# A change to a kernel

A Trainium2 kernel in raw Bass. Each change is traced through the code before it is run; then its result is given, and at the end why.

## The inputs

From the reference program:

~~~python
D_MODEL = 1024
BATCH = 1
SEQ = 256
DEPTH = 2
GRID_W = 64
CTX_LEN = 256
N_MIXERS = 4
Q_BLOCK = 128
ROPE_BASE = 10000.0
EPS = 1e-6
ADA_CHUNKS = 6
RET_HEADS = 4
RET_DK = D_MODEL // RET_HEADS
RET_DV = 2 * RET_DK
RET_CHUNK = 128
DIFF_HEADS = 8
DIFF_DH = D_MODEL // (2 * DIFF_HEADS)
DIFF_DV = 2 * DIFF_DH
NA_HEADS = 16
NA_DH = D_MODEL // NA_HEADS
NA_WIN_H = 8
NA_WIN_W = 16
MLA_HEADS = 16
MLA_Q_RANK = 256
MLA_KV_RANK = 128
MLA_NOPE = 64
MLA_ROPE = 32
MLA_V = 64
MLA_QK = MLA_NOPE + MLA_ROPE
FFN_HIDDEN = -(-8 * D_MODEL // (3 * 256)) * 256
N_MIXERS_2 = 2
D_FF = 4 * D_MODEL
CONV_WIDTH = 31
CONV_DIM = D_MODEL
MLSTM_INNER = 2 * D_MODEL
MLSTM_HEADS = 4
MLSTM_HEAD_DIM = MLSTM_INNER // MLSTM_HEADS
QKV_CONV_WIDTH = 5
CHUNK = 128
N_A = (DEPTH + 1) // 2
N_B = DEPTH // 2
ALPHA = (2 * DEPTH) ** 0.25
BETA = (8 * DEPTH) ** -0.25
LN_EPS = 1e-5
_drawn_inputs = setup_inputs
def setup_inputs(seed=0):
    out = dict(first_inputs(seed))
    for name, value in second_inputs(seed + 1).items():
        if name != "x":
            out[name + "_2"] = value
    return out
def setup_inputs(seed=0):
    import zlib
    import numpy as np
    out = dict(_drawn_inputs(seed))
    spreads = {}
    factors = {'ret_norm_g': 8.0,
     'diff_q_norm_g': 8.0,
     'diff_k_norm_g': 8.0,
     'diff_lambda': 8.0,
     'diff_subln_g': 24.052,
     'ada_b_2': 2.995,
     'conv_b_pw1_2': 8.0,
     'conv_b_dw_2': 8.0,
     'conv_ln_g_2': 35.719,
     'conv_ln_b_2': 41.824,
     'conv_b_pw2_2': 22.635,
     'ml_b_conv_2': 8.0,
     'ml_b_o_2': 26.115,
     'ml_gn_g_2': 28.546,
     'ml_skip_2': 28.586}
    for name, (base, spread) in spreads.items():
        noise = np.random.default_rng([zlib.crc32(name.encode()), seed]).standard_normal(out[name].shape)
        drawn = base * np.exp(spread * noise) if base else spread * noise
        out[name] = __import__('jax').numpy.asarray(drawn.astype(out[name].dtype))
    for name, factor in factors.items():
        out[name] = (out[name] * factor).astype(out[name].dtype)
    return out
~~~

## The kernel

This version passes the check below. Parts that the changes do not touch are left out, as marked.

~~~python
import math
from contextlib import ExitStack
import numpy as np
import concourse.bass as bass
from concourse import mybir
P = 128
D = 1024
LAT = 256
CTX = 256
TOK = LAT + CTX
DC = D // P
GRID_W = 64
RET_HEADS, RET_DK, RET_DV = 4, 256, 512
DIFF_HEADS, DIFF_DH, DIFF_DV = 8, 64, 128
FFN = 2816
FFN_C = FFN // P
MLP_HALF_C = 16
CONV_W, CONV_ROWS = 31, LAT // GRID_W
# ... lines 19 to 21 left out
CONV_OUT = CONV_IN - 2 * CONV_PAD
CONV_CTX = CONV_ROWS * ROW_PADDED
ML_INNER, ML_HEADS, ML_DH, ML_TAPS = 2048, 4, 512, 5
MLC = ML_INNER // P
ML_IN = LAT + CTX + 2 * (ML_TAPS - 1)
ML_OUT = ML_IN - (ML_TAPS - 1)
ML_CTX = LAT + ML_TAPS - 1
# ... lines 29 to 31 left out
ADA_TILES = 48
PHASES = [("ret_qk", 16), ("ret_v", 16), ("ret_g", 16), ("ret_out", 16), ("ffn0_in", 44), ("ffn0_out", 22),
          ("diff_qk", 16), ("diff_v", 8), ("diff_out", 8), ("ffn1_in", 44), ("ffn1_out", 22),
          ("pw1", 16), ("pw2", 8),
          ("mlp0a_in", 16), ("mlp0a_out", 16), ("mlp0b_in", 16), ("mlp0b_out", 16),
          ("up_x", 16), ("up_z", 16), ("ml_v", 32), ("ml_o", 64), ("ml_q", 32), ("ml_k", 32), ("down", 16),
          ("mlp1a_in", 16), ("mlp1a_out", 16), ("mlp1b_in", 16), ("mlp1b_out", 16)]
FIRST = {}
_n = 0
for _name, _count in PHASES:
    FIRST[_name] = _n
    _n += _count
N_TILES = _n
# ... lines 45 to 52 stand in the diff
_n = 0
for _name, _count in VEC_LAYOUT:
# ... lines 55 to 61 stand in the diff
    ACT = mybir.ActivationFunctionType
    ALU = mybir.AluOpType
    AX = mybir.AxisListType
    MUL, ADD, SUB, MAX, MIN = ALU.mult, ALU.add, ALU.subtract, ALU.max, ALU.min
    ctx = ExitStack()
    with ctx:
        base = (nc.sbuf_base + 31) // 32 * 32
        def at(name, shape, offset, dt=F32):
            return nc.alloc_sbuf_tensor_at(name, shape, dt, offset=base + offset)
        K = 1024
        RAW = at("w_raw", [P, SLOTS, 1024], 0)
# ... lines 73 to 75 left out
        H_AT, ARENA, TMP_AT, CONST_AT = 64 * K, 96 * K, 192 * K, 202 * K
        HHI = at("h_hi", [P, DC, TOK], H_AT, F32R)
        HLO = at("h_lo", [P, DC, TOK], H_AT + 16 * K, F32R)
        TMP = at("tmp", [P, 2560], TMP_AT)
        IDENT = at("ident", [P, P], CONST_AT)
        ONES = at("ones", [P, P], CONST_AT + 512)
# ... lines 82 to 87 stand in the diff
        ROPE = at("ret_rope", [P, 2, 2, LAT], ARENA + 64 * K)
        DECAY_E = at("ret_dist", [P, 6, 512], H_AT)
# ... lines 90 to 92 left out
        RSTAT = at("ret_stat", [P, 32], H_AT + 30 * K)
        LG = at("log_gamma", [P, 8], H_AT + 30 * K + 256)
        YHI = at("ret_y_hi", [P, 16, TOK], ARENA, F32R)
# ... lines 96 to 101 stand in the diff
        DO = at("diff_o", [P, 8, LAT], ARENA + 40 * K)
# ... lines 103 to 115 left out
        DCOL = at("diff_col", [P, 64], ARENA + 88 * K)
        CIN = at("conv_in", [P, 8, CONV_IN], ARENA)
        CACC = at("conv_acc", [P, 2, CONV_OUT], ARENA + 24 * K)
# ... lines 119 to 121 left out
        XMHI = at("xm_hi", [P, MLC, TOK], ARENA, F32R)
        XMLO = at("xm_lo", [P, MLC, TOK], ARENA + 32 * K, F32R)
# ... lines 124 to 126 left out
        MOG = at("ml_o_grp", [P, 2, 2, 1024], ARENA + 80 * K)
# ... lines 128 to 133 stand in the diff
        ROWS = at("ml_rows", [4, 16, 512], ARENA + 32 * K)
# ... lines 135 to 137 left out
        MO2 = at("ml_o2", [P, 2, 4096], H_AT)
# ... lines 139 to 145 stand in the diff
        GN_STATS, GN_AGGR = TMP[:, COLS_AT + 64:COLS_AT + 112], TMP[:, COLS_AT + 112:COLS_AT + 128]
        GN_VAR, GN_RSTD = TMP[:, COLS_AT + 128:COLS_AT + 136], TMP[:, COLS_AT + 136:COLS_AT + 144]
        GN_NMR = TMP[:, COLS_AT + 144:COLS_AT + 152]
# ... lines 149 to 154 stand in the diff
        def S(name):
            if name not in sems:
# ... lines 157 to 163 stand in the diff
            a = layer * 2 * ADA_TILES + (chunk * DC + c) * 2 + stream
# ... lines 165 to 167 left out
            return STREAMS[:T // LAT]
# ... lines 169 to 175 stand in the diff
                with eng.Fori(0, n) as i:
                    for s in range(body):
                        f(i * body + s, i, s)
            else:
                for s in range(n * body):
                    f(s, 0, s)
            for s in range(total - n * body):
                f(n * body + s, n, s)
        class Chain:
            def __init__(self, eng, sem):
                self.eng, self.sem, self.at = eng, sem, 0
            def __call__(self, ins):
                self.at = self.at + 1
                ins.then_inc(self.sem, 1)
                self.eng.wait_ge(self.sem, self.at)
# ... lines 191 to 212 stand in the diff
        @block.gpsimd
        def _(pool):
            pool.dma_start(VECS[:, :], vecs_d).then_inc(S("vecs_in"), 16)
            pool.dma_start(X[:, :, :], x_t).then_inc(S("x_in"), 16)
# ... lines 217 to 225 left out
            pool.wait_ge(S("tile_done"), FIRST["ret_g"] + COUNT["ret_g"])
# ... lines 227 to 229 left out
            pool.wait_ge(S("tile_done"), FIRST["ffn0_out"] + COUNT["ffn0_out"])
# ... lines 231 to 239 left out
            pool.wait_ge(S("tile_done"), FIRST["ffn1_out"] + COUNT["ffn1_out"])
# ... lines 241 to 251 left out
            for g in range(4):
                pool.wait_ge(S("o_done"), 4 * (g + 1))
                pool.dma_start(o_spill[:, :, 1024 * g:1024 * (g + 1)], MOG[:, g % 2, :, :])\
                    .then_inc(S(f"o_spilled{g % 2}"), 16)
# ... lines 256 to 269 stand in the diff
            mm = nc.tensor.matmul
# ... lines 271 to 289 left out
                    last.then_inc(S("tile_done"), 1)
                tiles(pe, COUNT[ph], body, tile)
            def gemm_cols(ph, T, hi, lo, ready, ready_base):
                g0, n = FIRST[ph], COUNT[ph]
                for k in range(n):
                    slot = (g0 + k) % SLOTS
                    pe.wait_ge(S("w_lo_done"), g0 + k + 1)
                    pe.wait_ge(S(ready), ready_base + k + 1)
                    for o in range(DC):
                        last = split_mm(PS[o][:, 0:T], w(slot, o * P, P), (hi[:, k, 0:T], lo[:, k, 0:T]),
                                        k == 0, k == n - 1)
                        if k == n - 1 and o < DC - 1:
                            last.then_inc(S("bank_done"), 1)
                    last.then_inc(S("tile_done"), 1)
# ... lines 304 to 317 left out
                    last.then_inc(S("tile_done"), 1)
# ... lines 319 to 323 left out
            def feature_sums(z, T, ready, ready_base, bank):
                for c in range(DC):
# ... lines 326 to 345 stand in the diff
# ... lines 346 to 387 left out
            def ffn(layer, T, q, m, xbase, in_free):
# ... lines 389 to 391 left out
# ... lines 392 to 398 stand in the diff
            pe.wait_ge(S("var_done"), 3)
            pe.wait_ge(S("diff_tab_in"), 32)
            g0 = FIRST["diff_qk"]
# ... lines 402 to 413 left out
                    last.then_inc(S("tile_done"), 1)
# ... lines 415 to 535 left out
                    last.then_inc(S("tile_done"), 1)
# ... lines 537 to 558 left out
            for d in range(2):
                for j in range(6):
                    row = ROWS[0:4, 12 + d, j * P:(j + 1) * P] if j < 4 else \
                        ROWS[0:4, 14 + d, (j - 4) * P:(j - 3) * P]
# ... lines 563 to 569 stand in the diff
                    if n >= 2:
                        pe.wait_ge(S("rb_copy"), n - 1)
                    mm(PS[5 + n % 2][:, 0:LAT], ROWS[0:4, 10, h * P:(h + 1) * P], ROWS[0:4, 14 + d, LAT:2 * LAT],
# ... lines 573 to 579 stand in the diff
# ... lines 580 to 612 left out
        def _(act):
            def f(out, in_, func, **kw):
                return nc.scalar.activation(out, in_, func, **kw)
# ... lines 616 to 619 left out
                    act.wait_ge(S("tile_done"), n - LOOKAHEAD)
                f(WHI[:, slot, :], RAW[:, slot, :], ACT.Copy).then_inc(S("w_hi_done"), 1)
            def hi_ahead(ph, t, s):
                n0 = FIRST[ph] + LOOKAHEAD
                hi(t + n0, (n0 + s) % SLOTS, first=isinstance(t, int) and t + n0 < SLOTS)
            def weights_only(ph):
                tiles(act, COUNT[ph], SLOTS, lambda t, i, s: hi_ahead(ph, t, s))
# ... lines 627 to 634 left out
            def h_hi(m, T):
                for c in range(DC):
                    act.wait_ge(S("raw_done"), m * DC + c + 1)
                    f(HHI[:, c, 0:T], tmp(c % 2, T), ACT.Copy).then_inc(S("h_hi_done"), 1)
            def log_sigmoid(q, a, e, u, l):
                act.wait_ge(S("ls_abs"), q + 1)
                f(e, a, ACT.Exp, scale=-1.0).then_inc(S("ls_exp"), 1)
# ... lines 642 to 648 stand in the diff
# ... lines 649 to 660 left out
                act.wait_ge(S("tile_done"), t + (FIRST["ret_g"] + 1))
# ... lines 662 to 683 left out
            for c in range(16):
                f(YHI[:, c, :], RG[:, c, :], ACT.Copy).then_inc(S("ret_y_hi_done"), 1)
            weights_only("ret_out")
            def ffn(layer, T, q, m, x0):
# ... lines 688 to 693 stand in the diff
                    if s % 2 == 0:
                        act.wait_ge(S("tile_done"), t + (FIRST[ph] + 1))
                        act.wait_ge(S(f"ffn{layer}_g_free"), p + 3)
# ... lines 697 to 703 stand in the diff
# ... lines 704 to 757 left out
                    act.wait_ge(S("tile_done"), FIRST["pw1"] + t + 1)
# ... lines 759 to 783 left out
                        act.wait_ge(S("tile_done"), t + (FIRST[ph] + 1))
# ... lines 785 to 795 left out
                act.wait_ge(S("tile_done"), t + (FIRST["up_x"] + 1))
# ... lines 797 to 800 left out
                act.wait_ge(S("tile_done"), t + (FIRST["up_z"] + 1))
# ... lines 802 to 804 left out
            for c in range(MLC):
                act.wait_ge(S("vt_tr"), c + 1)
# ... lines 807 to 827 stand in the diff
            for n in range(8):
                act.wait_ge(S("rb_mm"), n + 1)
                f(X[:, n, LAT:TOK], PS[5 + n % 2][:, 0:LAT], ACT.Copy).then_inc(S("rb_copy"), 1)
# ... lines 831 to 854 left out
        def _(dve):
# ... lines 856 to 858 left out
            def lo(n, slot):
                dve.wait_ge(S("w_hi_done"), n + 1)
                V.tensor_tensor(WLO[:, slot, :], RAW[:, slot, :], WHI[:, slot, :].bitcast(F32), SUB)\
                    .then_inc(S("w_lo_done"), 1)
# ... lines 863 to 870 stand in the diff
                    dve.wait_ge(S("bank_done"), banks[0])
                else:
                    dve.wait_ge(S("tile_done"), FIRST[ph] + tiles_in)
# ... lines 874 to 914 left out
            def log_sigmoid(q, x, a, e, u, l, t1, out):
# ... lines 916 to 924 left out
# ... lines 925 to 947 stand in the diff
            dve.wait_ge(S("rope_in"), 16)
            rot = tmp(4, LAT)
            for t in range(16):
                lo_ahead("ret_qk", t, t)
                dve.wait_ge(S("tile_done"), FIRST["ret_qk"] + t + 1)
# ... lines 953 to 957 left out
# ... lines 958 to 970 stand in the diff
                V.tensor_scalar(RG[:, t, :], RG[:, t, :], VECS[:, bass.ds(t + VEC["ret_norm_g"], 1)], None, MUL)\
# ... lines 972 to 977 left out
            for h in range(RET_HEADS):
# ... lines 979 to 1004 left out
                for t in range(4):
                    dve.wait_ge(S("on_t_done"), 4 * h + t + 1)
                    y = RG[:, 4 * h:4 * h + 4, t * P:(t + 1) * P]
                    V.tensor_tensor(y, PS[7][:, :].rearrange("p (f n) -> p f n", f=4), y, MUL)\
                        .then_inc(S("ret_y_done"), 1)
            dve.wait_ge(S("ret_y_done"), 16)
            for c in range(16):
# ... lines 1012 to 1025 stand in the diff
                        dve.wait_ge(S("tile_done"), t + (FIRST[ph] + 1))
# ... lines 1027 to 1038 stand in the diff
            modulate(2, TOK, 1, 0, True)
            dve.wait_ge(S("diff_tab_in"), 32)
            for t in range(16 + 3):
# ... lines 1042 to 1044 left out
                    dve.wait_ge(S("tile_done"), FIRST["diff_qk"] + t + 1)
# ... lines 1046 to 1066 left out
                if 0 <= u < 16:
                    dst = DK[:, u, 0:LAT] if u < 8 else DQ[:, u - 8, :]
                    dve.wait_ge(S("dqk_rot"), u + 1)
                    V.tensor_tensor(DRT[:, :], PS[6 + u % 2][:, 0:LAT], D_SIN, MUL)
# ... lines 1071 to 1078 stand in the diff
            own(V.tensor_tensor(DLAM[:, 0:64], DLAM[:, 0:64], DLAM[:, 64:128], MUL))
# ... lines 1080 to 1113 left out
                    V.tensor_copy(DO[:, h, :], PS[6 + h % 2][:, 0:LAT]).then_inc(S("d_ocopy"), 1)
            for h in range(DIFF_HEADS + 1):
# ... lines 1116 to 1122 left out
                if 0 <= g:
                    dve.wait_ge(S("do_std"), g + 1)
# ... lines 1125 to 1131 stand in the diff
            modulate(4, TOK, 2, 0, False, alpha=TOK)
# ... lines 1133 to 1138 left out
                dve.wait_ge(S("tile_done"), FIRST["pw1"] + t + 1)
# ... lines 1140 to 1181 left out
            def mlp(j, T, q, m, ln, x0):
                layer = 2 + j
                norm_x(ln, q, T, "ln1_g", "ln1_b", j)
                modulate(m, T, layer, 3, False, alpha=T)
                for n, half in enumerate("ab"):
# ... lines 1187 to 1192 stand in the diff
                        dve.wait_ge(S("m_sq_done"), t + (done + 1))
# ... lines 1194 to 1201 stand in the diff
# ... lines 1202 to 1215 left out
            GT = tmp(4)[0:16, :]
            def gate_add(n, mms):
                dve.wait_ge(S("gate_mm"), mms)
                if n == 0:
                    ins = V.tensor_scalar(GT, PS[0][0:16, :], vec("b_gate")[0:16, :], None, ADD)
                else:
                    ins = V.tensor_tensor(GT, PS[0][0:16, :], GT, ADD)
                ins.then_inc(S("gate_acc"), 1)
# ... lines 1224 to 1232 stand in the diff
                    bank_ready("ml_o", n, 4, 16 * (g + 1))
# ... lines 1234 to 1263 stand in the diff
                    bank_ready("ml_q", o, 8, MLC * (grp + 1))
# ... lines 1265 to 1271 stand in the diff
# ... lines 1272 to 1309 left out
            for h in range(ML_HEADS):
# ... lines 1311 to 1327 left out
                for d in range(2):
                    for t in range(2):
# ... lines 1330 to 1336 left out
# ... lines 1337 to 1343 stand in the diff
                own(V.tensor_tensor(MH[:, 0, t, :], MH[:, 0, t, :], MH[:, 1, t, :], ADD))
# ... lines 1345 to 1348 left out
            V.tensor_scalar(GN_VAR, GN_AGGR[:, 1:16:2], LN_EPS, None, ADD).then_inc(S("gn_var"), 1)
# ... lines 1350 to 1356 stand in the diff
# ... lines 1357 to 1381 left out
    consts = np.stack([ident, ones, tri_f, tri_b])
# ... lines 1383 to 1402 left out
def _rows(w):
    n = w.shape[1] // P
    return w.reshape(DC, P, n, P).transpose(2, 1, 0, 3).reshape(n, P, 1024)
def _pairs(a, b):
    return np.stack([a, b], axis=1).reshape(-1, P, 1024)
# ... lines 1408 to 1410 left out
def _chunks(v):
    return v.reshape(-1, P).T
def kernel(**inputs):
# ... lines 1414 to 1423 left out
    ret, diff, pw1 = a["ret_w_in"][0], a["diff_w_in"][0], a["conv_w_pw1_2"][0]
    up = a["ml_w_up_2"][0]
    diff_rows = _rows(diff[:, :2048])
    parts = [_rows(ret[:, :2048]), _cols(ret[:, 2048:4096]), _rows(ret[:, 4096:]), _cols(a["ret_w_out"][0]),
# ... lines 1428 to 1430 left out
             _cols(a["ml_w_q_2"][0]), _cols(a["ml_w_k_2"][0]), _cols(a["ml_w_down_2"][0]), *mlp(1),
# ... lines 1432 to 1443 stand in the diff
        "ret_norm_g": _chunks(a["ret_norm_g"][0]),
        "diff_q_g": np.tile(a["diff_q_norm_g"][0], 2)[:, None],
        "diff_k_g": np.tile(a["diff_k_norm_g"][0], 2)[:, None],
# ... lines 1447 to 1453 stand in the diff
        "b_dw": _chunks(a["conv_b_dw_2"][0]),
# ... lines 1455 to 1465 left out
    vecs = np.concatenate([named[name] for name, _ in VEC_LAYOUT], axis=1)
    assert vecs.shape == (P, N_VEC)
    consts, ret_rope, ret_decay, diff_tab, sel = _constants()
# ... lines 1469 to 1475 stand in the diff
# ... lines 1476 to 1483 left out
~~~

## The check

Each version is built for the chip and then run in the instruction-level simulator with its race detector on. The run must end, and the outputs must be finite and agree with the reference within bounds. A version can fail by a data race, a semaphore race, a deadlock, NaN or inf, wrong values, a read of memory that it has not written, or a refusal by the build. The simulator fills memory that was never written with NaN and refuses most reads of bytes that still belong to an earlier tile. The race detector takes semaphore waits and drains, with what follows from them, as order. Queue order serves between TensorE's matmuls and transposes, except in the row-tile case below; on another engine it does not order a compute instruction's write after an earlier compute instruction's read, whatever the distance. It also counts as data races, when nothing orders them, two engines on one PSUM bank and 32-partition quadrant, reads included; two matmuls from different row tiles of one tiling mode into one bank and quadrant; and two Pool instructions in which different Q7 cores both read or both write the same 16 partitions, the cores being counted from each operand's start partition. A wait on an engine's compute instruction covers its earlier compute instructions. Most reads of SBUF or PSUM bytes last written under another tensor's name are refused, padding included.

## Change 1, to the kernel above

~~~diff
--- before.py
+++ after.py
@@ -45,8 +45,9 @@
 COUNT = dict(PHASES)
 SLOTS = 4
 LOOKAHEAD = SLOTS - 1
+ADA_FIRST = 16
 VEC_LAYOUT = [("ret_norm_g", 16), ("diff_q_g", 1), ("diff_k_g", 1), ("subln_g", 1), ("ada_b", 4 * ADA_TILES),
-              ("c", 32), ("decay", 8), ("b_pw1", 16), ("w_dw", 8 * CONV_W), ("b_dw", 8), ("conv_ln_g", 8),
+              ("decay", 8), ("b_pw1", 16), ("w_dw", 8 * CONV_W), ("b_dw", 8), ("conv_ln_g", 8),
               ("conv_ln_b", 8), ("b_pw2", 8), ("ln1_g", 16), ("ln1_b", 16), ("ln2_g", 16), ("ln2_b", 16),
               ("ml_b_conv", 16), ("ml_w_conv", 16 * ML_TAPS), ("gn_g", 16), ("skip", 16), ("b_gate", 1)]
 VEC = {}
@@ -55,7 +56,7 @@
     VEC[_name] = _n
     _n += _count
 N_VEC = _n
-def program(nc, weights, ada, x_t, ctx2_t, vecs_d, consts_d, ret_rope_d, ret_decay_d, diff_tab_d, lam_d,
+def program(nc, weights, ada, c_rows_d, x_t, ctx2_t, vecs_d, consts_d, ret_rope_d, ret_decay_d, diff_tab_d, lam_d,
             b_o_d, w_gate_d, sel_d, out_d):
     F32 = mybir.dt.float32
     F32R = mybir.dt.float32r
@@ -82,6 +83,14 @@
         MOD = at("mod", [P, 4 * 2 * ADA_TILES], CONST_AT + 1024)
         VECS = at("vecs", [P, N_VEC], CONST_AT + 1024 + 1536)
         assert base + CONST_AT + 1024 + 1536 + 4 * N_VEC <= nc.sbuf_usable_end
+        def ada_area(name, offset):
+            return (at(f"ada_junk_{name}", [P, 1024], offset), at(f"ada_ring_{name}", [P, 2, 1024], offset + 4 * K),
+                    at(f"ada_rows_{name}", [P, 2, 1024], offset + 12 * K))
+        C_ROWS = at("c_rows", [P, 4, 1024], ARENA + 80 * K)
+        AREA_A = (at("ada_junk_a", [P, 1024], ARENA + 68 * K), at("ada_ring_a", [P, 2, 1024], ARENA + 72 * K),
+                  C_ROWS[:, 0:2, :])
+        AREA_B, AREA_E, AREA_F = (ada_area("b", H_AT), ada_area("e", ARENA + 44 * K), ada_area("f", ARENA + 64 * K))
+        ADA_RAW = at("ada_first", [P, ADA_FIRST, 1024], ARENA)
         QK = at("ret_qk_sb", [P, 16, TOK], ARENA)
         RV = at("ret_v_sb", [P, 4, 2048], ARENA + 32 * K)
         RG = at("ret_gate", [P, 16, TOK], ARENA + 64 * K)
@@ -96,6 +105,8 @@
         YLO = at("ret_y_lo", [P, 16, TOK], ARENA + 32 * K, F32R)
         FHI = at("ffn_hi", [P, FFN_C, TOK], ARENA, F32R)
         FLO = at("ffn_lo", [P, FFN_C, TOK], ARENA + FFN_C * TOK * 4, F32R)
+        FHI1 = at("ffn1_hi", [P, FFN_C, LAT], ARENA, F32R)
+        FLO1 = at("ffn1_lo", [P, FFN_C, LAT], ARENA + FFN_C * LAT * 4, F32R)
         DQ = at("diff_q", [P, 8, LAT], ARENA)
         DK = at("diff_k", [P, 8, TOK], ARENA + 8 * K)
         DV = at("diff_v", [P, 4, 1024], ARENA + 24 * K)
@@ -128,6 +139,7 @@
         XCL = at("ml_xc_lat", [P, MLC, LAT], ARENA + 64 * K)
         MQ = at("ml_q", [P, MLC, LAT], ARENA + 80 * K)
         MQC = at("ml_q_ctx", [P, 8, LAT], TMP_AT)
+        XC = at("ml_xc", [P, MLC, TOK], H_AT)
         MK = at("ml_k", [P, MLC, TOK], H_AT)
         MV2 = at("ml_v2", [P, 4, 2048], ARENA)
         MH = at("ml_h", [P, 2, 2, 2048], ARENA + 32 * K)
@@ -139,7 +151,7 @@
         MZ2 = at("ml_z2", [P, MLC, LAT], ARENA + 80 * K)
         MYHI = at("ml_y_hi", [P, MLC, LAT], ARENA, F32R)
         MYLO = at("ml_y_lo", [P, MLC, LAT], ARENA + 16 * K, F32R)
-        M_PAD, M_ACC, M_XC = TMP[:, 0:ML_IN], TMP[:, 520:520 + ML_OUT], TMP[:, 1040:1040 + TOK]
+        M_PAD, M_ACC = TMP[:, 0:ML_IN], TMP[:, 520:520 + ML_OUT]
         COLS_AT = 4 * 512
         M_COLS, M_TRI = TMP[:, COLS_AT:COLS_AT + 48], TMP[:, COLS_AT + 256:COLS_AT + 512]
         M_DEN, M_NEG = TMP[:, COLS_AT + 48:COLS_AT + 49], TMP[:, COLS_AT + 49:COLS_AT + 50]
@@ -149,6 +161,7 @@
         LS_RET = [TMP[:, COLS_AT + 8 * i:COLS_AT + 8 * i + 8] for i in range(5)]
         z_spill = nc.dram_tensor("z_spill", (P, MLC, LAT), F32).ap()
         v_spill = nc.dram_tensor("v_spill", (P, 4, 2048), F32).ap()
+        c_spill = nc.dram_tensor("c_spill", (P, 4, 1024), F32).ap()
         o_spill = nc.dram_tensor("o_spill", (P, 2, 4096), F32).ap()
         PS = [ctx.enter_context(nc.psum_tensor(f"bank{i}", [P, 512], F32)) for i in range(8)]
         sems = {}
@@ -157,7 +170,7 @@
                 sems[name] = ctx.enter_context(nc.semaphore(name))
             return sems[name]
         raw_full = [S(f"raw_full{s}") for s in range(SLOTS)]
-        ADA_ROUNDS = 4 * ADA_TILES // SLOTS
+        ada_full = [S(f"ada_full{s}") for s in range(2)]
         def vec(name, c=0, n=1):
             return VECS[:, VEC[name] + c:VEC[name] + c + n]
         def mod(layer, chunk, c, stream):
@@ -169,7 +182,7 @@
         def tmp(i, n=512):
             return TMP[:, 512 * i:512 * i + n]
         def raw_full_value(n, slot):
-            return 16 * (ADA_ROUNDS + 1) + 4 * (n - slot)
+            return 4 * (n - slot) + 16
         def tiles(eng, total, body, f):
             n = total // body
             if n > 1:
@@ -191,22 +204,71 @@
         block = ctx.enter_context(nc.Block())
         @block.sync
         def _(sp):
-            for s in range(SLOTS):
-                sp.dma_start(RAW[:, s, :], ada[s]).then_inc(raw_full[s], 16)
-            with sp.Fori(1, ADA_ROUNDS) as i:
-                for s in range(SLOTS):
-                    sp.wait_ge(S("ada_used"), i * SLOTS + (s + 1 - SLOTS))
-                    sp.dma_start(RAW[:, s, :], ada[i * SLOTS + s]).then_inc(raw_full[s], 16)
-            for s in range(SLOTS):
-                sp.wait_ge(S("ada_used"), 4 * ADA_TILES + s + 1 - SLOTS)
-                sp.dma_start(RAW[:, s, :], weights[s]).then_inc(raw_full[s], 16)
-            with sp.Fori(1, N_TILES // SLOTS) as i:
-                for s in range(SLOTS):
-                    sp.wait_ge(S("w_lo_done"), i * SLOTS + (s + 1 - SLOTS))
-                    sp.dma_start(RAW[:, s, :], weights[i * SLOTS + s]).then_inc(raw_full[s], 16)
-            for n in range(N_TILES, N_TILES + LOOKAHEAD):
+            sp.dma_start(C_ROWS[:, 0:2, :], c_rows_d[:, 0:2, :]).then_inc(S("c_rows_in"), 16)
+            for n in range(ADA_FIRST):
+                sp.dma_start(ADA_RAW[:, n, :], ada[n]).then_inc(S(f"ada_first{n // DC}"), 16)
+            for n in range(SLOTS):
+                sp.dma_start(RAW[:, n, :], weights[n]).then_inc(raw_full[n], 16)
+            sp.dma_start(C_ROWS[:, 2:4, :], c_rows_d[:, 2:4, :]).then_inc(S("c_rows2_in"), 16)
+            for n in range(SLOTS, SLOTS + LOOKAHEAD):
                 sp.wait_ge(S("w_lo_done"), n + 1 - SLOTS)
                 sp.dma_start(RAW[:, n % SLOTS, :], weights[n]).then_inc(raw_full[n % SLOTS], 16)
+            def load_ada(g, slot, area):
+                sp.dma_start(area[1][:, slot, :], ada[g + ADA_FIRST]).then_inc(ada_full[slot], 16)
+            def rows_and_ada(g, layer, area):
+                first = 0 if layer < 2 else 2
+                sp.wait_ge(S("ada_used"), g)
+                sp.dma_start(area[2][:, :, :], c_spill[:, first:first + 2, :]).then_inc(S("c_rows_back"), 16)
+                for slot in range(2):
+                    load_ada(g + slot, slot, area)
+            def load_phase(ph, n_ada=0, g0=0, area=None, goes_on=False):
+                n0 = FIRST[ph] + SLOTS + LOOKAHEAD
+                total = COUNT[ph] - (SLOTS if ph == PHASES[-1][0] else 0)
+                paired = n_ada if goes_on or not n_ada else n_ada - 4
+                def step(t, s, with_ada):
+                    slot = (n0 + s) % SLOTS
+                    sp.wait_ge(S("w_lo_done"), t + (n0 + 1 - SLOTS))
+                    sp.dma_start(RAW[:, slot, :], weights[t + n0]).then_inc(raw_full[slot], 16)
+                    if with_ada:
+                        sp.wait_ge(S("ada_used"), t + (g0 + 1))
+                        load_ada(t + (g0 + 2), s % 2, area)
+                tiles(sp, paired, 4, lambda t, i, s: step(t, s, True))
+                for t in range(paired, n_ada):
+                    step(t, t, t < n_ada - 2)
+                tiles(sp, total - n_ada, 4, lambda t, i, s: step(t + n_ada, s + n_ada, False))
+            for slot in range(2):
+                load_ada(slot, slot, AREA_A)
+            load_phase("ret_qk", 16, 0, AREA_A, goes_on=True)
+            sp.wait_ge(S("silu_c_done"), 2)
+            sp.dma_start(c_spill, C_ROWS[:, :, :]).then_inc(S("c_spilled"), 16)
+            load_phase("ret_v", 16, 16, AREA_A)
+            load_phase("ret_g")
+            sp.wait_ge(S("c_spilled"), 16)
+            sp.wait_ge(S("ret_y_done"), 16)
+            rows_and_ada(32, 1, AREA_B)
+            load_phase("ret_out", 16, 32, AREA_B)
+            load_phase("ffn0_in")
+            sp.wait_ge(S("tile_done"), FIRST["ffn0_out"])
+            rows_and_ada(48, 1, AREA_B)
+            load_phase("ffn0_out", 16, 48, AREA_B)
+            load_phase("diff_qk")
+            rows_and_ada(64, 1, AREA_E)
+            load_phase("diff_v", 8, 64, AREA_E)
+            sp.wait_ge(S("d_ocopy"), DIFF_HEADS)
+            rows_and_ada(72, 1, AREA_F)
+            load_phase("diff_out", 8, 72, AREA_F)
+            sp.wait_ge(S("tile_done"), FIRST["ffn1_in"])
+            rows_and_ada(80, 3, AREA_E)
+            load_phase("ffn1_in", 44, 80, AREA_E, goes_on=True)
+            load_phase("ffn1_out", 4, 124, AREA_E)
+            load_phase("pw1")
+            load_phase("pw2")
+            rows_and_ada(128, 3, AREA_F)
+            load_phase("mlp0a_in", 16, 128, AREA_F, goes_on=True)
+            load_phase("mlp0a_out", 16, 144, AREA_F, goes_on=True)
+            load_phase("mlp0b_in", 16, 160, AREA_F)
+            for ph, _ in PHASES[PHASES.index(("mlp0b_out", 16)):]:
+                load_phase(ph)
             sp.wait_ge(S("x_final"), DC)
             sp.dma_start(out_d, X[:, :, 0:LAT]).then_inc(S("out_stored"), 16)
             sp.wait_ge(S("out_stored"), 16)
@@ -256,14 +318,14 @@
             pool.wait_ge(S("tile_done"), FIRST["ml_k"] + COUNT["ml_k"])
             pool.wait_ge(S("v_spilled"), 16)
             pool.dma_start(MV2[:, :, :], v_spill).then_inc(S("v_back"), 16)
-            pool.dma_start(ROWS[0:4, 10, :], sel_d).then_inc(S("sel_in"), 16)
+            pool.dma_start(ROWS[0:4, 10, :], sel_d).then_inc(S("v_back"), 16)
             pool.wait_ge(S("rows_done"), 2)
             pool.dma_start(tmp(4)[:, 256:512], consts_d[2:4].rearrange("a p n -> p a n")).then_inc(S("tri_in"), 16)
             pool.wait_ge(S("ml_scores_done"), ML_HEADS)
             for g in range(2):
                 pool.wait_ge(S(f"o_spilled{g}"), 32)
             pool.dma_start(MO2[:, :, :], o_spill).then_inc(S("o_back"), 16)
-            pool.dma_start(MZ2[:, :, :], z_spill).then_inc(S("z_back"), 16)
+            pool.dma_start(MZ2[:, :, :], z_spill).then_inc(S("o_back"), 16)
             lo_split(7, LAT)
         @block.tensor
         def _(pe):
@@ -326,20 +388,8 @@
                     pe.wait_ge(S(ready), ready_base + c + 1)
                     last = mm(PS[bank][:, 0:T], ONES[:, :], z[:, c, 0:T], start=c == 0, stop=c == DC - 1)
                 last.then_inc(S("ln_sum_done"), 1)
-            pe.wait_ge(S("silu_c_done"), 1)
-            for blk in range(2):
-                with pe.Fori(0, 2 * ADA_TILES // 8) as i:
-                    for s in range(8):
-                        slot = s % SLOTS
-                        pe.wait_ge(raw_full[slot], i * 32 + (16 * (blk * 24 + s // SLOTS) + 16))
-                        for k in range(DC):
-                            last = mm(PS[7][:, bass.ds(i * 16 + (blk * 192 + 2 * s), 2)],
-                                      RAW[:, slot, k * P:(k + 1) * P],
-                                      vec("c", blk * 16 + 2 * k, 2), start=k == 0, stop=k == DC - 1)
-                        last.then_inc(S("ada_used"), 1)
             pe.wait_ge(S("consts_in"), 32)
             square_sums(0, TOK, 0)
-            pe.wait_ge(S("mod_done"), 1)
             pe.wait_ge(S("var_done"), 1)
             gemm_rows("ret_qk", TOK, 0, ["qk_free"], 16)
             for grp in range(2):
@@ -392,7 +442,8 @@
                 gemm_rows(f"ffn{layer}_in", T, m, in_free)
                 for name in in_free:
                     pe.wait_ge(S(name), 4 + 22)
-                gemm_cols(f"ffn{layer}_out", T, FHI, FLO, f"f_lo_done{layer}", 0)
+                fhi, flo = (FHI, FLO) if layer == 0 else (FHI1, FLO1)
+                gemm_cols(f"ffn{layer}_out", T, fhi, flo, "f_lo_done", FFN_C * layer)
             ffn(0, TOK, 1, 1, 8, ["ffn0_a_free", "ffn0_g_free"])
             pe.wait_ge(S("x_upd"), 16)
             square_sums(2, TOK, 0)
@@ -563,7 +614,7 @@
                     last = mm(PS[4][:, (d * 6 + j) * 4:(d * 6 + j) * 4 + 4], row, IDENT[0:4, 0:4],
                               start=True, stop=True)
             last.then_inc(S("ml_cols"), 1)
-            pe.wait_ge(S("sel_in"), 16)
+            pe.wait_ge(S("v_back"), 32)
             for d in range(2):
                 for h in range(ML_HEADS):
                     n = d * 4 + h
@@ -573,7 +624,6 @@
                        start=True, stop=True).then_inc(S("rb_mm"), 1)
             pe.wait_ge(S("rb_copy"), 8)
             pe.wait_ge(S("ml_cols_copy"), 1)
-            pe.wait_ge(S("v_back"), 16)
             for h in range(ML_HEADS):
                 if h:
                     pe.wait_ge(S("ml_p"), 4 * h)
@@ -642,7 +692,10 @@
                 act.wait_ge(S("ls_u"), q + 1)
                 f(l, u, ACT.Ln).then_inc(S("ls_ln"), 1)
             act.wait_ge(S("vecs_in"), 16)
-            f(vec("c", 0, 32), vec("c", 0, 32), ACT.Silu).then_inc(S("silu_c_done"), 1)
+            act.wait_ge(S("c_rows_in"), 16)
+            f(C_ROWS[:, 0:2, :], C_ROWS[:, 0:2, :], ACT.Silu).then_inc(S("silu_c_done"), 1)
+            act.wait_ge(S("c_rows2_in"), 16)
+            f(C_ROWS[:, 2:4, :], C_ROWS[:, 2:4, :], ACT.Silu).then_inc(S("silu_c_done"), 1)
             act.wait_ge(S("x_in"), 16)
             for n in range(LOOKAHEAD):
                 hi(n, n, first=True)
@@ -688,6 +741,7 @@
                 squares(q, T, X, "x_upd", x0)
                 h_hi(m, T)
                 ph = f"ffn{layer}_in"
+                fhi = FHI if layer == 0 else FHI1
                 def tile(t, i, s):
                     hi_ahead(ph, t, s)
                     p = i * 4 + s // 2
@@ -697,7 +751,7 @@
                         f(tmp(3 + s // 2 % 2, T), PS[s][:, 0:T], ACT.Silu).then_inc(S(f"ffn{layer}_a_free"), 1)
                     else:
                         act.wait_ge(S(f"ffn{layer}_g_free"), p + 5)
-                        f(FHI[:, p, 0:T], tmp(s // 2 % 2, T), ACT.Copy).then_inc(S(f"f_hi_done{layer}"), 1)
+                        f(fhi[:, p, 0:T], tmp(s // 2 % 2, T), ACT.Copy).then_inc(S("f_hi_done"), 1)
                 tiles(act, COUNT[ph], 8, tile)
                 weights_only(f"ffn{layer}_out")
             ffn(0, TOK, 1, 1, 0)
@@ -807,21 +861,28 @@
                 if c >= 2:
                     act.wait_ge(S("gate_mm"), c - 1)
                 f(tmp(c % 2), PS[1 + c % 2][:, :], ACT.Copy).then_inc(S("vt_done"), 1)
+            def x_conv(k):
+                act.wait_ge(S("mconv_done"), k + 1)
+                f(XC[:, k, 0:LAT], M_ACC[:, 0:LAT], ACT.Silu, bias=vec("ml_b_conv", k))
+                f(XC[:, k, LAT:TOK], M_ACC[:, ML_CTX:ML_CTX + CTX], ACT.Silu, bias=vec("ml_b_conv", k))\
+                    .then_inc(S("xc_done"), 1)
             for g in range(4):
                 for k in range(16):
-                    hi_ahead("ml_o", 16 * g + k, 16 * g + k)
+                    t = 16 * g + k
+                    hi_ahead("ml_o", t, t)
+                    if t >= 5 and t % 4 == 1:
+                        x_conv((t - 5) // 4)
                 for n in range(4):
                     t, half = n // 2, n % 2
                     o = MOG[:, g % 2, t, half * 512:(half + 1) * 512]
                     act.wait_ge(S("o_add"), 4 * g + n + 1)
                     f(o, o, ACT.Sigmoid).then_inc(S("o_done"), 1)
+            x_conv(MLC - 1)
+            act.wait_ge(S("tile_done"), FIRST["ml_q"])
             for k in range(32):
                 hi_ahead("ml_q", k, k)
                 if k < MLC:
-                    act.wait_ge(S("mconv_done"), k + 1)
-                    f(M_XC[:, 0:LAT], M_ACC[:, 0:LAT], ACT.Silu, bias=vec("ml_b_conv", k))
-                    own(f(M_XC[:, LAT:TOK], M_ACC[:, ML_CTX:ML_CTX + CTX], ACT.Silu, bias=vec("ml_b_conv", k)))
-                    f(XMHI[:, k, :], M_XC, ACT.Copy).then_inc(S("xc_hi_done"), 1)
+                    f(XMHI[:, k, :], XC[:, k, :], ACT.Copy).then_inc(S("xc_hi_done"), 1)
             weights_only("ml_k")
             for d in range(2):
                 log_sigmoid(1 + d, ROWS[0:4, 4, :], ROWS[0:4, 5, :], ROWS[0:4, 6, :], ROWS[0:4, 7, :])
@@ -863,8 +924,32 @@
             def lo_ahead(ph, t, s):
                 n0 = FIRST[ph] + LOOKAHEAD
                 lo(t + n0, (n0 + s) % SLOTS)
-            def weights_only(ph):
-                tiles(dve, COUNT[ph], SLOTS, lambda t, i, s: lo_ahead(ph, t, s))
+            def ada_product(a, tile, area):
+                junk, _, rows = area
+                for st in range(2):
+                    ins = V.scalar_tensor_tensor(junk[:, :] if st == 0 else tile, tile, 1.0, rows[:, st, :], MUL, MUL,
+                                                 accum_out=MOD[:, bass.ds(a * 2 + st, 1)])
+                return ins
+            def ada_tile(t, i, s, body, g0, area):
+                dve.wait_ge(ada_full[s % 2], i * (8 * body) + 16 * ((g0 + s) // 2 + 1))
+                if g0 or not isinstance(t, int) or t:
+                    dve.wait_ge(S("ada_used"), t + g0)
+                ada_product(t + (g0 + ADA_FIRST), area[1][:, s % 2, :], area).then_inc(S("ada_used"), 1)
+            def ada_finish(a0, a1):
+                for st in range(2):
+                    own(V.tensor_tensor(MOD[:, 2 * a0 + st:2 * a1:2], MOD[:, 2 * a0 + st:2 * a1:2],
+                                        vec("ada_b", a0, a1 - a0), ADD))
+                for a in range(a0, a1, DC):
+                    if a // DC % 6 in (1, 4):
+                        own(V.tensor_scalar(MOD[:, 2 * a:2 * (a + DC)], MOD[:, 2 * a:2 * (a + DC)], 1.0, None, ADD))
+            def rows_back(n):
+                dve.wait_ge(S("c_rows_back"), 16 * n)
+            def weights_only(ph, n_ada=0, g0=0, area=None):
+                def both(t, i, s):
+                    lo_ahead(ph, t, s)
+                    ada_tile(t, i, s, SLOTS, g0, area)
+                tiles(dve, n_ada, SLOTS, both)
+                tiles(dve, COUNT[ph] - n_ada, SLOTS, lambda t, i, s: lo_ahead(ph, t + n_ada, s + n_ada))
             def bank_ready(ph, o, n_banks, tiles_in):
                 if o < n_banks - 1:
                     banks[0] += 1
@@ -925,23 +1010,14 @@
                 own(V.tensor_tensor(e, e, l, ADD))
                 own(V.tensor_scalar(a, x, 0.0, None, MIN))
                 own(V.tensor_tensor(out, a, e, SUB))
+            dve.wait_ge(S("silu_c_done"), 1)
+            for n in range(ADA_FIRST):
+                dve.wait_ge(S(f"ada_first{n // DC}"), 16 * DC)
+                own(ada_product(n, ADA_RAW[:, n, :], AREA_A))
+            dve.wait_ge(S("vecs_in"), 16)
+            ada_finish(0, ADA_FIRST)
             for n in range(LOOKAHEAD):
                 lo(n, n)
-            dve.wait_ge(S("ada_used"), 4 * ADA_TILES)
-            dve.wait_ge(S("vecs_in"), 16)
-            for layer in range(4):
-                a, b = layer * 2 * ADA_TILES, (layer + 1) * 2 * ADA_TILES
-                for st in range(2):
-                    own(V.tensor_tensor(MOD[:, a + st:b:2], PS[7][:, a + st:b:2],
-                                        vec("ada_b", layer * ADA_TILES, ADA_TILES), ADD))
-                for chunk in (1, 4):
-                    scales = MOD[:, a + 2 * DC * chunk:a + 2 * DC * (chunk + 1)]
-                    last = V.tensor_scalar(scales, scales, 1.0, None, ADD)
-                    if (layer, chunk) == (3, 4):
-                        last.then_inc(S("mod_done"), 1)
-                        dve.wait_ge(S("mod_done"), 1)
-                    else:
-                        own(last)
             dve.wait_ge(S("x_in"), 16)
             variance(0, TOK, 0, EPS)
             modulate(0, TOK, 0, 0, True)
@@ -958,13 +1034,17 @@
                 dve.wait_ge(S("qk_free"), 8 + t + 1)
                 V.tensor_tensor(QK[:, t, 0:LAT], QK[:, t, 0:LAT], rot, ADD).then_inc(S("qk_rope_done"), 1)
                 dve.wait_ge(S("qk_rope_done"), t + 1)
+                ada_tile(t, 0, t, 16, 0, AREA_A)
             for grp in range(2):
                 for k in range(8):
                     lo_ahead("ret_v", 8 * grp + k, 8 * grp + k)
+                    ada_tile(8 * grp + k, 0, 8 * grp + k, 16, 16, AREA_A)
                 for b in range(8):
                     bank_ready("ret_v", b, 8, 8 * (grp + 1))
                     V.tensor_copy(RV[:, b // 2, 1024 * grp + 512 * (b % 2):1024 * grp + 512 * (b % 2) + 512],
                                   PS[b][:, :]).then_inc(S("rv_free"), 1)
+            dve.wait_ge(S("ada_used"), 32)
+            ada_finish(ADA_FIRST, 48)
             def ret_gate(t, i, s):
                 lo_ahead("ret_g", t, s)
                 dve.wait_ge(S("rg_free"), t + 9)
@@ -1012,14 +1092,20 @@
                 dve.wait_ge(S("ret_y_hi_done"), c + 1)
                 V.tensor_tensor(YLO[:, c, :], RG[:, c, :], YHI[:, c, :].bitcast(F32), SUB)\
                     .then_inc(S("ret_y_lo_done"), 1)
-            weights_only("ret_out")
+            rows_back(1)
+            weights_only("ret_out", 16, 32, AREA_B)
+            dve.wait_ge(S("ada_used"), 48)
+            ada_finish(48, 64)
             residual("ret_out", TOK, 0, 2, 0)
             def ffn(layer, T, q, m, x0):
                 variance(q, T, 0, EPS)
                 modulate(m, T, layer, 3, True)
                 ph = f"ffn{layer}_in"
+                fhi, flo = (FHI, FLO) if layer == 0 else (FHI1, FLO1)
                 def tile(t, i, s):
                     lo_ahead(ph, t, s)
+                    if layer == 1:
+                        ada_tile(t, i, s, 8, 80, AREA_E)
                     if s % 2:
                         p = i * 4 + s // 2
                         raw = tmp(s // 2 % 2, T)
@@ -1027,12 +1113,22 @@
                         dve.wait_ge(S(f"ffn{layer}_a_free"), p + 5)
                         V.tensor_tensor(raw, PS[s][:, 0:T], tmp(3 + s // 2 % 2, T), MUL)\
                             .then_inc(S(f"ffn{layer}_g_free"), 1)
-                        dve.wait_ge(S(f"f_hi_done{layer}"), p + 1)
-                        V.tensor_tensor(FLO[:, p, 0:T], raw, FHI[:, p, 0:T].bitcast(F32), SUB)\
-                            .then_inc(S(f"f_lo_done{layer}"), 1)
-                        dve.wait_ge(S(f"f_lo_done{layer}"), p + 1)
+                        dve.wait_ge(S("f_hi_done"), p + (FFN_C * layer + 1))
+                        V.tensor_tensor(flo[:, p, 0:T], raw, fhi[:, p, 0:T].bitcast(F32), SUB)\
+                            .then_inc(S("f_lo_done"), 1)
+                        dve.wait_ge(S("f_lo_done"), p + (FFN_C * layer + 1))
+                if layer == 1:
+                    rows_back(5)
                 tiles(dve, COUNT[ph], 8, tile)
-                weights_only(f"ffn{layer}_out")
+                if layer == 0:
+                    rows_back(2)
+                    weights_only("ffn0_out", 16, 48, AREA_B)
+                    dve.wait_ge(S("ada_used"), 64)
+                    ada_finish(64, 80)
+                else:
+                    weights_only("ffn1_out", 4, 124, AREA_E)
+                    dve.wait_ge(S("ada_used"), 128)
+                    ada_finish(96, 144)
                 residual(f"ffn{layer}_out", T, layer, 5, x0)
             ffn(0, TOK, 1, 1, 8)
             variance(2, TOK, 0, EPS)
@@ -1071,8 +1167,12 @@
                     own(V.tensor_tensor(dst, dst, D_COS, MUL))
                     V.tensor_tensor(dst, dst, DRT[:, :], ADD).then_inc(S("dqk_rope"), 1)
                     dve.wait_ge(S("dqk_rope"), u + 1)
+            rows_back(3)
             for k in range(8):
                 lo_ahead("diff_v", k, k)
+                ada_tile(k, 0, k, 8, 64, AREA_E)
+            dve.wait_ge(S("ada_used"), 72)
+            ada_finish(80, 88)
             for b in range(8):
                 bank_ready("diff_v", b, 8, 8)
                 V.tensor_copy(DV[:, b // 2, 512 * (b % 2):512 * (b % 2) + 512], PS[b][:, :]).then_inc(S("dv_free"), 1)
@@ -1125,7 +1225,10 @@
                     own(V.reciprocal(tmp(1 + g % 2, LAT), tmp(1 + g % 2, LAT)))
                     V.scalar_tensor_tensor(DO[:, g, :], DO[:, g, :], DCOL[:, 1:2], tmp(1 + g % 2, LAT), MUL, MUL)\
                         .then_inc(S("do_norm"), 1)
-            weights_only("diff_out")
+            rows_back(4)
+            weights_only("diff_out", 8, 72, AREA_F)
+            dve.wait_ge(S("ada_used"), 80)
+            ada_finish(88, 96)
             residual("diff_out", LAT, 1, 2, 16)
             ffn(1, LAT, 3, 3, 24)
             dve.wait_ge(S("ctx2_in"), 16)
@@ -1187,6 +1290,8 @@
                     ph, free, done = f"mlp{j}{half}_in", S(f"mlp{j}{half}_free"), 16 * (2 * j + n)
                     def tile(t, i, s):
                         lo_ahead(ph, t, s)
+                        if j == 0:
+                            ada_tile(t, i, s, 8, 128 + 32 * n, AREA_F)
                         raw, r = tmp(s % 2, T), tmp(3 + s % 2, T)
                         dve.wait_ge(S("m_relu_done"), t + (done + 1))
                         V.tensor_tensor(raw, r, r, MUL).then_inc(S("m_sq_done"), 1)
@@ -1194,8 +1299,16 @@
                         dve.wait_ge(S("m_hi_done"), t + (done + 1))
                         V.tensor_tensor(MLO[:, t, 0:T], raw, MHI[:, t, 0:T].bitcast(F32), SUB).then_inc(free, 1)
                         dve.wait_ge(free, t + 9)
+                    if j == 0 and n == 0:
+                        rows_back(6)
                     tiles(dve, 16, 8, tile)
-                    weights_only(f"mlp{j}{half}_out")
+                    if j == 0 and n == 0:
+                        weights_only("mlp0a_out", 16, 144, AREA_F)
+                    else:
+                        weights_only(f"mlp{j}{half}_out")
+                    if j == 0 and n == 1:
+                        dve.wait_ge(S("ada_used"), 176)
+                        ada_finish(144, 192)
                     residual(f"mlp{j}{half}_out", T, layer, 5, x0 + 8 * n)
                 norm_x(ln + 1, q + 1, T, "ln2_g", "ln2_b", j, final=j == 1)
             mlp(0, TOK, 5, 5, 1, 40)
@@ -1224,9 +1337,29 @@
                 dve.wait_ge(S("gate_acc"), n + 1)
             gate_add(0, 16)
             dve.wait_ge(S("b_o_in"), 16)
+            own(V.memset(M_PAD, 0.0))
+            dve.wait_ge(S("v_spilled"), 16)
+            def conv_chunk(k):
+                for dst, cols in ((2, slice(0, LAT)), (ML_CTX + 2, slice(LAT, TOK))):
+                    last = V.tensor_tensor(M_PAD[:, dst:dst + LAT], XMHI[:, k, cols].bitcast(F32),
+                                           XMLO[:, k, cols].bitcast(F32), ADD)
+                own(last)
+                if k:
+                    dve.wait_ge(S("xc_done"), k)
+                for j in range(ML_TAPS):
+                    x_j, w_j = M_PAD[:, j:j + ML_OUT], vec("ml_w_conv", k * ML_TAPS + j)
+                    if j == 0:
+                        own(V.tensor_scalar(M_ACC, x_j, w_j, None, MUL))
+                    elif j < ML_TAPS - 1:
+                        own(V.scalar_tensor_tensor(M_ACC, x_j, w_j, M_ACC, MUL, ADD))
+                    else:
+                        V.scalar_tensor_tensor(M_ACC, x_j, w_j, M_ACC, MUL, ADD).then_inc(S("mconv_done"), 1)
+                        dve.wait_ge(S("mconv_done"), k + 1)
             for g in range(4):
                 for k in range(16):
                     lo_ahead("ml_o", 16 * g + k, 16 * g + k)
+                    if k % 4 == 3:
+                        conv_chunk(4 * g + k // 4)
                 if g >= 2:
                     dve.wait_ge(S(f"o_spilled{g % 2}"), 16)
                 for n in range(4):
@@ -1234,30 +1367,17 @@
                     a = 1024 * g + 512 * (n % 2)
                     V.tensor_tensor(MOG[:, g % 2, n // 2, 512 * (n % 2):512 * (n % 2) + 512], PS[4 * (g % 2) + n][:, :],
                                     BO[:, a:a + 512], ADD).then_inc(S("o_add"), 1)
-            own(V.memset(M_PAD, 0.0))
-            dve.wait_ge(S("o_add"), 16)
             for grp in range(2):
                 for k in range(MLC):
                     lo_ahead("ml_q", MLC * grp + k, MLC * grp + k)
-                    if grp:
-                        continue
-                    for dst, cols in ((2, slice(0, LAT)), (ML_CTX + 2, slice(LAT, TOK))):
-                        own(V.tensor_tensor(M_PAD[:, dst:dst + LAT], XMHI[:, k, cols].bitcast(F32),
-                                            XMLO[:, k, cols].bitcast(F32), ADD))
-                    for j in range(ML_TAPS):
-                        x_j, w_j = M_PAD[:, j:j + ML_OUT], vec("ml_w_conv", k * ML_TAPS + j)
-                        if j == 0:
-                            own(V.tensor_scalar(M_ACC, x_j, w_j, None, MUL))
-                        elif j < ML_TAPS - 1:
-                            own(V.scalar_tensor_tensor(M_ACC, x_j, w_j, M_ACC, MUL, ADD))
-                        else:
-                            V.scalar_tensor_tensor(M_ACC, x_j, w_j, M_ACC, MUL, ADD).then_inc(S("mconv_done"), 1)
-                    dve.wait_ge(S("xc_hi_done"), k + 1)
-                    own(V.tensor_copy(XCL[:, k, :], M_XC[:, 0:LAT]))
-                    V.tensor_tensor(XMLO[:, k, :], M_XC, XMHI[:, k, :].bitcast(F32), SUB).then_inc(S("xc_lo_done"), 1)
-                    dve.wait_ge(S("xc_lo_done"), k + 1)
-                for g in range(2):
-                    dve.wait_ge(S(f"o_spilled{g}"), 32)
+                    if grp == 0:
+                        dve.wait_ge(S("xc_hi_done"), k + 1)
+                        V.tensor_tensor(XMLO[:, k, :], XC[:, k, :], XMHI[:, k, :].bitcast(F32), SUB)\
+                            .then_inc(S("xc_lo_done"), 1)
+                if grp == 0:
+                    for g in range(2):
+                        dve.wait_ge(S(f"o_spilled{g}"), 32)
+                    own(V.tensor_copy(XCL[:, :, :], XC[:, :, 0:LAT]))
                 if grp:
                     dve.wait_ge(S("gate_mm"), 32)
                 for o in range(DC):
@@ -1265,7 +1385,6 @@
                     V.tensor_copy(MQ[:, 8 * grp + o, :], PS[o][:, 0:LAT])
                     V.tensor_copy(MQC[:, o, :], PS[o][:, LAT:TOK]).then_inc(S("q_done"), 1)
                 gate_add(1 + grp, 16 + 16 * (grp + 1))
-            dve.wait_ge(S("v_spilled"), 16)
             for grp in range(2):
                 for k in range(MLC):
                     lo_ahead("ml_k", MLC * grp + k, MLC * grp + k)
@@ -1337,7 +1456,7 @@
                         V.tensor_scalar(MH[:, d, t, 512 * h:512 * (h + 1)], PS[6 + n % 2][:, :], den, None, MUL)\
                             .then_inc(S("ml_h_done"), 1)
                         dve.wait_ge(S("ml_h_done"), n + 1)
-            dve.wait_ge(S("o_back"), 16)
+            dve.wait_ge(S("o_back"), 32)
             for t in range(2):
                 for d in range(2):
                     own(V.tensor_tensor(MH[:, d, t, :], MH[:, d, t, :], MO2[:, t, 2048 * d:2048 * (d + 1)], MUL))
@@ -1350,7 +1469,6 @@
             dve.wait_ge(S("gn_std"), 1)
             own(V.reciprocal(GN_RSTD, GN_VAR))
             V.scalar_tensor_tensor(GN_NMR, GN_AGGR[:, 0:16:2], -1.0, GN_RSTD, MUL, MUL).then_inc(S("gn_nmr"), 1)
-            dve.wait_ge(S("z_back"), 16)
             for c in range(MLC):
                 y = tmp(c % 2, LAT)
                 if c >= 2:
@@ -1432,12 +1550,13 @@
              np.zeros((LOOKAHEAD, P, 1024), f32)]
     weights = np.concatenate(parts)
     assert weights.shape[0] == N_TILES + LOOKAHEAD
-    ada = np.concatenate([_rows(a["ada_w"][0]), _rows(a["ada_w"][1]), _rows(a["ada_w_2"][0]), _rows(a["ada_w_2"][1])])
+    ada = np.concatenate([w.T.reshape(ADA_TILES, P, D) for w in (a["ada_w"][0], a["ada_w"][1],
+                                                                 a["ada_w_2"][0], a["ada_w_2"][1])])
+    c_rows = np.broadcast_to(np.stack([a["c"][0], a["c_ctx"], a["c_2"][0], a["c_ctx_2"]])[None], (P, 4, D))
     def tokens(x):
         return x.T.reshape(DC, P, -1).transpose(1, 0, 2)
     x_t = np.concatenate([tokens(a["x"][0]), tokens(a["ctx"][0])], axis=2)
     ctx2_t = tokens(a["ctx_2"][0])
-    c_cols = [np.stack([_chunks(a["c" + s][0]), _chunks(a["c_ctx" + s])], axis=2).reshape(P, 16) for s in ("", "_2")]
     b_gate = np.zeros((P, 1), f32)
     b_gate[:16, 0] = a["ml_b_gate_2"][0]
     named = {
@@ -1447,7 +1566,6 @@
         "subln_g": a["diff_subln_g"][0][:, None],
         "ada_b": np.concatenate([_chunks(a["ada_b"][0]), _chunks(a["ada_b"][1]), _chunks(a["ada_b_2"][0]),
                                  _chunks(a["ada_b_2"][1])], axis=1),
-        "c": np.concatenate(c_cols, axis=1),
         "decay": np.broadcast_to(a["ret_decay_logit"][0].reshape(1, 8), (P, 8)),
         "b_pw1": _chunks(a["conv_b_pw1_2"][0]),
         "w_dw": a["conv_w_dw_2"][0].T.reshape(DC, P, CONV_W).transpose(1, 0, 2).reshape(P, -1),
@@ -1469,7 +1587,7 @@
     lam = np.broadcast_to(a["diff_lambda"][0].reshape(1, 256), (P, 256))
     b_o = np.broadcast_to(a["ml_b_o_2"][0].reshape(1, 4096), (P, 4096))
     w_gate = a["ml_w_gate_2"][0].reshape(3, MLC, P, 16).transpose(2, 0, 1, 3).reshape(P, 3, 256)
-    arrays = {"weights": weights, "ada": ada, "x_t": x_t, "ctx2_t": ctx2_t, "vecs": vecs, "consts": consts,
+    arrays = {"weights": weights, "ada": ada, "c_rows": c_rows, "x_t": x_t, "ctx2_t": ctx2_t, "vecs": vecs, "consts": consts,
               "ret_rope": ret_rope, "ret_decay": ret_decay, "diff_tab": diff_tab, "lam": lam, "b_o": b_o,
               "w_gate": w_gate, "sel": sel}
     arrays = {k: np.ascontiguousarray(v) for k, v in arrays.items()}
~~~

### Trace

1. The hunks in order.
- Constants: `ADA_FIRST = 16` is added and `("c", 32)` leaves VECS.
- Signature: `c_rows_d` is added.
- Tensors: C_ROWS (ARENA+80K to 96K); AREA_A (junk 68K to 72K, ring 72K to 80K); AREA_B at H_AT; AREA_E at ARENA+44K; AREA_F at ARENA+64K; ADA_RAW (ARENA 0 to 64K).
- More tensors: FHI1/FLO1 from ARENA and XC at H_AT; `c_spill` in DRAM; `ada_full0/1` replace the ADA rounds of `raw_full`.
- SP: rewritten as `load_phase`, `rows_and_ada` and `load_ada`.
- Pool: `sel_in` merges into `v_back`, `z_back` into `o_back`.
- PE: the ada matmuls in PS[7] go; ffn semaphores merge; `v_back` is waited at 32.
- ACT: Silu on C_ROWS, `x_conv` during ml_o, XC replacing M_XC.
- DVE: `ada_product`, `ada_tile`, `ada_finish`, `rows_back`; ada work in many phases; `conv_chunk` moves into ml_o; XCL becomes one copy.
- Host: transposed ada, broadcast `c_rows`.

2. `raw_full_value` is now `4 * (n - slot) + 16`. Tile 0 needs 16 on slot 0, tile 4 needs 32, tile 7 on slot 3 needs 32. Each slot gets 16 per load. SP starts with 4 tiles, then 4, 5, 6 behind `w_lo_done` 1, 2, 3. The last phase loads 16 - 4 = 12 from FIRST+7, ending at N_TILES+2, which is the final of N_TILES+3 tiles. The counts agree.

3. Ring counts. `load_ada(t + (g0 + 2), s % 2, area)` follows `ada_used >= t + g0 + 1`. In ret_qk, t=0 loads ring tile 2 into slot 0 after tile 0 is used; t=15 loads tile 17. In ret_v, t=0 loads tile 18; paired is 12, and t=12, 13 load 30 and 31. DVE waits `16 * ((g0 + s) // 2 + 1)`: tile 0 needs 16 on slot 0, tile 17 needs 144 on slot 1, tile 31 needs 256. With a loop of body 8, each iteration adds 64, which is four loads per slot. No two loads of one slot are in flight together, so each value has one meaning.

4. Could SP and DVE wait on each other? In ret_qk, DVE's `lo_ahead` at t makes `w_lo_done` t+4, exactly what SP's step t needs, and `ada_tile` makes `ada_used` t+1. PE needs tile t, loaded long before. `rows_back` arguments 1 to 6 match the six `rows_and_ada` calls at 32, 48, 64, 72, 80, 128. No cycle is seen.

5. The first ada pass. DVE waits `silu_c_done` 1 and `ada_first0` at 16*8 = 128, so all eight loads have landed. Then `own(ada_product(n, ADA_RAW[:, n, :], AREA_A))`. Inside, for st=0 the output is `junk[:, :]` and the inputs are `tile` and `rows[:, 0, :]`; for st=1 the output is `tile` itself, with inputs `tile` and `rows[:, 1, :]`. Bytes for n=0 are ARENA 0 to 4K. Operands are SBUF fp32, all starting at partition 0, so no quadrant difference arises. MOD columns 0 and 1 are distinct.

6. Question: what orders the st=1 write of `tile` after the st=0 read of `tile`? Only `return ins` hands back the second instruction, and `own` increments and waits on that. The first has no increment. Between the two calls there is neither a wait nor a drain. Both are VectorE instructions, and the check states that queue order off TensorE does not order a write after an earlier read. The Trainium skill's Vector page describes a pipeline flush between operations, yet calls it a start-to-start gap and warns that it is no visibility fence; under the rule here it supplies no order. The st=1 instruction reading its own output in place is one instruction. The pair remains open.

7. Does something later or earlier close it? `own` of product n comes after both instructions, so it orders n against n+1: `junk` rewritten at n+1 is safe. In `ada_tile`, `dve.wait_ge(S("ada_used"), t + g0)` does the same for the previous tile. Neither lies between st=0 and st=1 of one tile. The surrounding code puts a wait at matching places: the ffn tile follows its FLO subtraction with `dve.wait_ge(S("f_lo_done"), ...)` before `raw` is rewritten. The unordered pair therefore recurs for each of the 192 ada tiles, the first being n=0, on every schedule.

8. C_ROWS against RG. RG spans ARENA+64K to 96K, so RG[:, 8:16] covers C_ROWS. `sp.dma_start(c_spill, C_ROWS[:, :, :])` reads it, and the only printed wait on `c_spilled` stands after `load_phase("ret_g")`. Writers of RG tile 8 follow `tile_done` of ret_g. That chain passes through later weight DMAs on SP's queue. The Trainium skill's DMA page says completion is not FIFO per issuing engine, though within one queue of one SDMA engine an earlier descriptor has finished reading when a later one completes. The detector counts semaphore waits, and none printed covers this read. Part of the ret_g code is left out, so this is a second, less settled exposure.

9. Moved conv work. `conv_chunk` writes two disjoint parts of M_PAD and owns the last, which covers the first. `if k: dve.wait_ge(S("xc_done"), k)` precedes the rewrite of M_ACC. At ml_o t=5, ACT runs `x_conv(0)`, after DVE's chunk at k=3; at t=61 it runs 14, and 15 follows the loop. `mconv_done` 16 comes from DVE's k=15 in group 3, before its bank copies. XC at H_AT is written once `v_spilled` lets the conv begin. XCL is now written after both `o_spilled` waits at 32. These close on the printed lines.

10. Merged semaphores. `v_back` at 32 needs both DMAs whole, and `o_back` at 32 likewise. `f_hi_done` and `f_lo_done` run 1 to 22 for layer 0 and 23 to 44 for layer 1, matching `FFN_C * layer`. These hold.

11. Weighing. The ring counts, rows counts and merged semaphores agree. The unordered write over `tile` in `ada_product` is certain, sits in DVE's first work and precedes the c_spill overlap. The forecast is a data race reported on the ADA_RAW bytes of tile 0, between the two products.

Verdict before the run: it fails with a data race (chance of passing: 15 in 100).

### Result

The version passed the check.

## Why change 1 passed

A near version failed with a semaphore race:

~~~text
SemaphoreRace: SP (I-769) increments semaphore 105:ada_full1 from 640 to 656 and is not ordered after DVE (I-20955)'s wait for it >= 640, which can be met by SP (I-761) (incremented it to 640) and also by this update: on hardware the wait may pass after either.
~~~

From that version to this one:

~~~diff
--- before.py
+++ after.py
@@ -218,4 +218,5 @@
             def rows_and_ada(g, layer, area):
                 first = 0 if layer < 2 else 2
+                sp.wait_ge(S("ada_used"), g)
                 sp.dma_start(area[2][:, :, :], c_spill[:, first:first + 2, :]).then_inc(S("c_rows_back"), 16)
                 for slot in range(2):
~~~

The place most easily broken is where the ada ring restarts after a gap. The checker's message gives the deciding rule: an increment that could also satisfy a wait must be ordered after that wait, or after the increments that the wait counted.

Each slot receives 16 per load, so DVE's wait `16 * ((g0 + s) // 2 + 1)` is 640 on `ada_full1` for ring tile 79, the last in diff_out. The next load into slot 1 is tile 81, issued by `rows_and_ada(80, 3, AREA_E)`, and it raises the count to 656. These numbers match the message; that this is the pair follows from the arithmetic.

Nothing else orders them. SP's last wait in `load_phase("diff_out", 8, 72, AREA_F)` is met by DVE's `lo_ahead` at t=7, which precedes `ada_tile` for tile 79. `sp.wait_ge(S("tile_done"), FIRST["ffn1_in"])` follows PE, which needs w_lo_done, not tile 79.

The added `sp.wait_ge(S("ada_used"), g)` with g=80 is met only after DVE has used tile 79, hence after its wait. Inside a phase, `sp.wait_ge(S("ada_used"), t + (g0 + 1))` does the same job.

On a chip. No chip run of this version is shown, and a pass in the simulator leaves that open.

The trace in hindsight. Step 11 went wrong: it called the fault of steps 6 and 7 certain and forecast a race from it. Steps 6 and 7 held that the st=1 write of `tile` has nothing ordering it after the st=0 read, "on every schedule"; the pass does not refute that, it shows only that the checker reports no race on this pair. No printed line orders the pair. Why the checker does not report it is not shown. It may be the accumulator output: the Trainium skill's Vector page counts an op with an accumulator output as two instructions, which the steps never considered. The pipeline flush does not settle it: the same page lets an op that is not held start before the pipe empties, and by its model these ops, whose operands all start in one quadrant, are not held.

Step 8's exposure was overstated too. The spill and the later weight loads use SP's queue over 128 partitions, and the skill's DMA page says that within one queue of one SDMA engine an earlier descriptor has finished reading when a later one completes. The weight for RG tile 8 is loaded after the spill.

Step 3's "each value has one meaning" was tested only inside a phase. Step 4 counted six `rows_and_ada` calls but never quoted `sp.wait_ge(S("ada_used"), g)`, which keeps the claim true at handovers.

To carry over. When a DMA ring with per-slot semaphores stops in one phase and restarts in another, check that the first load of the restart is ordered after the consumer's last wait on that slot, or after the increments that this wait counted, not only after a different engine's progress.
